# A change to a kernel

A Trainium2 kernel in raw Bass. Each change is traced through the code before it is run; then its result is given, and at the end why.

## The inputs

From the reference program:

~~~python
D_MODEL = 1024
BATCH = 1
SEQ = 256
DEPTH = 2
GRID_W = 64
CTX_LEN = 256
CONV_WIDTH = 512
CONV_K = 31
N_HEADS = 8
QK_DIM = 64
V_DIM = 2 * QK_DIM
ATTN_WIDTH = N_HEADS * V_DIM
QK_COLS = N_HEADS * 2 * QK_DIM
D_FF = 4 * D_MODEL
ROPE_BASE = 10000.0
N_FREQ_AXIS = QK_DIM // 4
Q_BLOCK = 128
EPS = 1e-6
CONV_OFF = 0
Q_OFF = CONV_OFF + 2 * CONV_WIDTH
K_OFF = Q_OFF + QK_COLS
V_OFF = K_OFF + QK_COLS
GATE_OFF = V_OFF + ATTN_WIDTH
IN_COLS = GATE_OFF + 2 * D_MODEL
A_HEAD_DIM = 64
A_Q_HEADS = 8
A_KV_HEADS = 2
WINDOW = 128
ROPE_THETA = 10000.0
B_HEADS = 4
B_HEAD_DIM = 128
B_CONV = 4
B_CHUNK = 64
LRU_WIDTH = D_MODEL
LRU_BLOCKS = 4
LRU_CONV = 4
LRU_C = 8.0
D_FF_2 = 4 * D_MODEL
A_Q_W = A_Q_HEADS * A_HEAD_DIM
A_KV_W = A_KV_HEADS * A_HEAD_DIM
B_W = B_HEADS * B_HEAD_DIM
HYB_SPLITS = (A_Q_W, A_KV_W, A_KV_W, 3 * B_W, B_W, B_HEADS, B_HEADS)
HYB_PROJ = A_Q_W + 2 * A_KV_W + 4 * B_W + 2 * B_HEADS
MIX_W = A_Q_W + B_W
N_HYB = (DEPTH + 1) // 2
N_REC = DEPTH // 2
def setup_inputs(seed=0):
    out = dict(first_inputs(seed))
    for name, value in second_inputs(seed + 1).items():
        if name != "x":
            out[name + "_2"] = value
    return out
def setup_inputs(seed=0):
    import zlib
    import numpy as np
    out = dict(_drawn_inputs(seed))
    spreads = {}
    factors = {'norm1_g': 8.0,
     'b_gate': 8.0,
     'q_norm_g': 8.0,
     'k_norm_g': 8.0,
     'lam_q': 5.13,
     'lam_k': 4.202,
     'attn_norm_g': 8.0,
     'b_dw': 8.0,
     'conv_ln_g': 8.0,
     'conv_ln_b': 8.0,
     'norm2_g': 3.929,
     'hyb_sinks_2': 64.0,
     'hyb_norm_w_2': 23.746,
     'rec_conv_b_2': 3.19,
     'rec_b_a_2': 49.888,
     'rec_b_x_2': 8.0}
    for name, (base, spread) in spreads.items():
        noise = np.random.default_rng([zlib.crc32(name.encode()), seed]).standard_normal(out[name].shape)
        drawn = base * np.exp(spread * noise) if base else spread * noise
        out[name] = __import__('jax').numpy.asarray(drawn.astype(out[name].dtype))
    for name, factor in factors.items():
        out[name] = (out[name] * factor).astype(out[name].dtype)
    return out
~~~

## The kernel

This version passes the check below. Parts that the changes do not touch are left out, as marked.

~~~python
import math
from contextlib import ExitStack, contextmanager
import numpy as np
import concourse.bass as bass
from concourse import mybir
F32 = mybir.dt.float32
F32R = mybir.dt.float32r
ALU = mybir.AluOpType
ACT = mybir.ActivationFunctionType
AX = mybir.AxisListType
P = 128
D = 1024
KT = D // P
SEQ = 256
# ... lines 15 to 34 left out
B_CONV = 4
B_CHUNK = 64
XT3 = 12
PAIRS = 2 * B_HEADS
LEVELS = 6
LRU_BLOCKS = 4
LRU_C = 8.0
CHUNK = 2048
CC = CHUNK // KT
# ... lines 44 to 55 left out
    at, out = 0, {}
# ... lines 57 to 60 left out
COLS, COLS_N = layout([
# ... lines 62 to 79 left out
        at, n = table[name]
# ... lines 81 to 111 left out
def chunk_plan():
    every = range(KT)
    plan = []
    def cols(name, l, c0, n, kts=every, width=CC):
        plan.extend((name, l, kts, range(c, c + width)) for c in range(c0, c0 + n * width, width))
    def mlp(w1, w2, l):
        up = [(w1, l, every, range(CC * s, CC * s + CC)) for s in range(FF_STEPS)]
        down = [(w2, l, range(2 * s, 2 * s + 2), range(D)) for s in range(FF_STEPS)]
# ... lines 120 to 124 left out
    for l in range(DEPTH):
        if l == 0:
            cols("w_ada", l, 0, ADA_FIRST)
        for half in range(2):
            cols("w_in", l, half * CC, 1)
            cols("w_in", l, CONV_W + half * CC, 1)
        cols("w_in", l, D, 4)
        cols("w_in", l, 2 * D, 4)
        cols("w_in", l, 3 * D, 4)
        cols("w_ada", l, ADA_FIRST * CC, ADA_CHUNKS - ADA_FIRST)
        if l + 1 < DEPTH:
            cols("w_ada", l + 1, 0, ADA_FIRST)
        cols("w_conv_out", l, 0, 2, range(CT), 2 * CC)
        cols("w_in", l, 4 * D, 4)
        cols("w_attn_out", l, 0, 4)
        cols("w_in", l, 5 * D, 4)
        cols("w_out", l, 0, 4)
        mlp("w_mlp1", "w_mlp2", l)
    cols("hyb_w_in_2", 0, 0, 11)
# ... lines 144 to 152 stand in the diff
CHUNKS = len(chunk_plan())
WHOLE = [name == "w_ada" for name, *_ in chunk_plan()]
class Tally:
    def __init__(self, eng):
        self.eng, self.n, self.per, self.j = eng, {"g": FIRST_GEMM}, {}, None
        self.last = 0
    def at(self, key, ahead=0):
        v = self.n.get(key, 0) + ahead
        return v if self.j is None or not self.per.get(key) else self.j * self.per[key] + v
    def up(self, key, k=1):
        self.n[key] = self.n.get(key, 0) + k
    def one(self, key):
        self.up(key)
        return 1
    def next(self, key, k=1):
        self.up(key, k)
        return self.at(key)
# ... lines 170 to 183 left out
def build_program(nc, a):
    with ExitStack() as ctx:
# ... lines 186 to 192 left out
        cols = sb("cols", [P, COLS_N])
# ... lines 194 to 200 left out
        small = sb("small", [P, 64])
# ... lines 202 to 243 left out
        gH = place("g_hi", 0, [P, KT, SEQ], F32R)
        gL = place("g_lo", 8, [P, KT, SEQ], F32R)
# ... lines 246 to 255 left out
        cx = place("cx", 68, [P, XT3, SEQ + B_CONV - 1])
        cy = place("cy", 81, [P, XT3, SEQ])
# ... lines 258 to 282 left out
        xr = place("xr", 16, [P, KT, SEQ + B_CONV - 1])
        xc = place("xc", 25, [P, KT, SEQ])
        xcH = place("xc_hi", 33, [P, KT, SEQ], F32R)
        xcL = place("xc_lo", 41, [P, KT, SEQ], F32R)
        ga = place("ga", 49, [P, KT, SEQ])
        gi = place("gi", 57, [P, KT, SEQ])
        gg = place("gg", 65, [P, KT, SEQ])
        gt = place("gt", 73, [P, KT, SEQ])
        g3 = place("g3", 81, [P, KT, SEQ])
        outrow = place("outrow", 64, [P, 2, D])
        def col(name, i=None):
            at, n = COLS[name]
            return cols[:, at:at + n] if i is None else cols[:, at + i:at + i + 1]
# ... lines 296 to 314 left out
        def S(name):
            if name not in sem:
                sem[name] = ctx.enter_context(nc.semaphore(name))
            return sem[name]
# ... lines 319 to 321 left out
        gemm_done = S("gemm_done")
        d_free, a_free = S("d_free"), S("a_free")
# ... lines 324 to 333 left out
        a_ready = S("a_ready")
# ... lines 335 to 338 left out
        conv2 = S("conv2")
# ... lines 340 to 343 left out
        dve_step = S("dve_step")
        exT_ready = S("exT_ready")
        ex_ready = S("ex_ready")
        ff_hi = S("ff_hi")
        ff_ready = S("ff_ready")
        ff_squared = S("ff_squared")
# ... lines 350 to 355 stand in the diff
        gsum = S("gsum")
        h_hi = S("h_hi")
        h_ready = S("h_ready")
        hg_ready = S("hg_ready")
        inv = S("inv")
# ... lines 361 to 376 left out
        o_split = S("o_split")
# ... lines 378 to 406 left out
        var_ready = S("var_ready")
# ... lines 408 to 413 left out
        xc_split = S("xc_split")
# ... lines 415 to 421 left out
        d_before = {}
# ... lines 423 to 437 left out
        def _(sp):
            sp.dma_start(cols[:, :], a["cols"]).then_inc(loaded, 16)
# ... lines 440 to 458 left out
        def _(pe):
# ... lines 460 to 472 left out
            def d_bank():
                if not (t.j is None and t.n.get("d", 0) < DB):
                    pe.wait_ge(d_free, t.at("d", 1 - DB))
# ... lines 476 to 478 left out
            def a_bank():
                if not (t.j is None and t.n.get("a", 0) < AB):
                    pe.wait_ge(a_free, t.at("a", 1 - AB))
                b = DB + t.slot("a", AB)
                t.up("a")
                return psum[:, b, :]
            def product(out, terms, chunk_ends):
                for i, (wh, wl, vh, vl, weights_stay) in enumerate(terms):
                    pair = (lambda w, v: (w, v)) if weights_stay else (lambda w, v: (v, w))
                    mm(out, *pair(wh, vh), start=i == 0, stop=False)
                    low = mm(out, *pair(wl, vh), start=False, stop=False)
                    last = mm(out, *pair(wh, vl), start=False, stop=i == len(terms) - 1)
                if chunk_ends:
                    low.then_inc(chunk_used, 1)
                last.then_inc(gemm_done, 1)
                t.up("g")
            def gemm_T(bank, H, L, T, kts=KT, mts=2, hk=0):
                wh, wl = (w.rearrange("p (k n) -> p k n", k=kts) for w in open_chunk())
                for m in range(mts):
                    out = bank()[:, 0:T]
                    c = slice(m * P, m * P + P)
                    product(out, [(wh[:, k, c], wl[:, k, c], H[:, hk + k, 0:T], L[:, hk + k, 0:T], True)
                                  for k in range(kts)], m == mts - 1)
            def gemm_M(bank, H, L, tts, halfway=None):
                wh, wl = (w.rearrange("p (k n) -> p k n", k=KT) for w in open_chunk())
                for tt in range(tts):
                    if halfway and tt == tts // 2:
                        halfway()
                    out = bank()[:, 0:CC]
# ... lines 508 to 518 stand in the diff
                            hh, lh, hl = (H[:, k, c], wh[:, k, :]), (H[:, k, c], wl[:, k, :]), (L[:, k, c], wh[:, k, :])
                        else:
                            hh, lh, hl = (wh[:, k, c], H[:, k, 0:T]), (wl[:, k, c], H[:, k, 0:T]), (wh[:, k, c], L[:, k, 0:T])
                        mm(out, *hh, start=k == 0, stop=False)
                        low = mm(out, *lh, start=False, stop=False)
                        last = mm(out, *hl, start=False, stop=k == KT - 1)
                        if k == KT - 1:
                            last.then_inc(gemm_done, 1)
                low.then_inc(chunk_used, 1)
                t.up("g", 2)
            def column_sums(src, tiles, T, out, ready):
                for k in range(tiles):
                    if ready:
                        pe.wait_ge(S(ready), t.next(ready))
                    last = mm(out[:, 0:T], ones, src(k), start=k == 0, stop=k == tiles - 1)
# ... lines 534 to 550 left out
            def moved_d():
                pe.wait_ge(d_free, t.at("d"))
            def moved_a():
                pe.wait_ge(a_free, t.at("a"))
            def mlp(T, each=None):
                def up():
                    gemm_T(a_bank, hH_, hL_, T)
                def down(par, each=None):
                    for i in range(2):
                        pe.wait_ge(ff_ready, t.next("ff_ready"))
                    wh, wl = (w.rearrange("p (k n) -> p k n", k=2) for w in open_chunk())
# ... lines 562 to 588 left out
            pe.sem_inc(gemm_done, FIRST_GEMM)
# ... lines 590 to 800 left out
            pe.wait_ge(cy_ready, t.next("cy_ready", XT3))
# ... lines 802 to 807 left out
            for g in range(4):
# ... lines 809 to 811 left out
                for h in range(B_HEADS):
                    src = (qtok if g < 2 else ktok)[:, 4 * (g % 2) + h, :]
# ... lines 814 to 872 left out
            for c in range(SEQ // B_CHUNK):
# ... lines 874 to 878 left out
                b = d_bank()
# ... lines 880 to 883 left out
                b = d_bank()
                for h in range(4):
                    mm(b[:, h * P:h * P + P], cy[:, h, tt * P:tt * P + P], state[:, h, :], start=True, stop=False)
# ... lines 887 to 889 left out
                if c + 1 < SEQ // B_CHUNK:
                    b = d_bank()
# ... lines 892 to 896 left out
            for k in range(KT):
                b = d_bank()
                for tt in range(2):
                    src = (oA if k < 4 else oB)[:, tt, (k % 4) * P:(k % 4) * P + P]
                    last = pe.transpose(b[:, tt * P:tt * P + P], src, ident)
                last.then_inc(turned, t.one("turned"))
            moved_d()
            for c in range(4):
                gemm_T(d_bank, gH, gL, T)
            layer_norm()
            mlp2()
# ... lines 908 to 926 stand in the diff
            pe.wait_ge(x_done, t.next("x_done", 4))
            for g in range(4):
                b = d_bank()
                for k in range(4):
                    last = pe.transpose(b[:, k * P:k * P + P],
# ... lines 932 to 934 left out
        def _(act):
# ... lines 936 to 942 left out
            def next_hi():
                n = t.n.get("chunk", 0) + AHEAD
                if n < CHUNKS and not WHOLE[n]:
# ... lines 946 to 948 left out
                    act.wait_ge(gemm_done, t.at("g", -t.last))
                    f(w_hi[:, s, :], raw[:, s, :], ACT.Copy).then_inc(hi_done, 1)
                t.up("chunk")
            def chunk(tiles, evac=None):
                next_hi()
                t.last = tiles
                for i in range(tiles):
                    t.up("g")
                    if evac:
                        act.wait_ge(gemm_done, t.at("g"))
                        evac(i, a_result())
# ... lines 960 to 966 left out
            def split_hi(dst, src, ready, done):
                act.wait_ge(S(ready), t.next(ready))
                f(dst, src, ACT.Copy).then_inc(S(done), t.one(done))
            def gate_tile(gate, b, bias, T):
# ... lines 971 to 974 left out
                f(g, b[:, 0:T], ACT.Sigmoid, **({"bias": bias} if bias is not None else {})).then_inc(gate_ready, t.one("gate_ready"))
                act.wait_ge(gate_ready, t.at("gate_ready"))
                act.sem_inc(a_free, 1)
            def squares(src, dst, tiles, ready, done):
                for k in range(tiles):
# ... lines 980 to 992 stand in the diff
                        gained(k - 1)
                rms_of(T)
                gained(KT - 2)
                gained(KT - 1)
                for k in range(KT):
                    act.wait_ge(x_scaled, t.next("x_scaled"))
                    for v in range(T // SEQ):
                        c = slice(v * SEQ, v * SEQ + SEQ)
                        last = f(mix[:, k, c], mix[:, k, c], ACT.Identity,
                                 bias=mods[:, l, 3 * KT * which + k, v:v + 1])
                    last.then_inc(y_ready, t.one("y_ready"))
                    split_own(k, T)
# ... lines 1005 to 1007 left out
            def rms_of(T):
                act.wait_ge(sums, t.next("sums"))
                f(root[:, 0:T // QUADS], psum[:, 6, 0:T // QUADS], ACT.Sqrt, bias=eps6,
                  scale=1.0 / D).then_inc(root_ready, t.one("root_ready"))
            def root_of(bank, T, n, eps):
                act.wait_ge(sums, t.next("sums"))
                f(root[:, 0:T], bank[:, 0:T], ACT.Sqrt, bias=eps, scale=1.0 / n).then_inc(root_ready, t.one("root_ready"))
            def mlp(T):
                def up(par):
                    next_hi()
                    t.last = 2
                    for m in range(2):
                        t.up("g")
                        act.wait_ge(gemm_done, t.at("g"))
                        b = a_result()
                        f(ff[:, m, 0:T], b[:, 0:T], ACT.Relu).then_inc(a_free, 1)
                    for m in range(2):
                        act.wait_ge(ff_squared, t.next("ff_squared"))
                        f(ffH[:, par, m, 0:T], ffsq[:, par, m, 0:T], ACT.Copy).then_inc(ff_hi, 1)
# ... lines 1027 to 1041 left out
            f(cond[:, :, 0:2], col("cond").rearrange("p (k v) -> p k v", v=2), ACT.Silu).then_inc(cond_silu, t.one("cond_silu"))
            for l, segs in LAYERS:
                TX, TA = segs * SEQ, SEQ + CTX
                if l == 0:
                    for k in range(KT):
                        act.wait_ge(d_free, k + 1)
# ... lines 1048 to 1070 left out
                def turned_qk(c):
                    to, T = (qT, TX) if c < 4 else (kT, TA)
                    for h in range(2):
                        act.wait_ge(turned, t.next("turned"))
                        f(to[:, 2 * (c % 4) + h, 0:T], a_result()[:, 0:T], ACT.Copy).then_inc(a_free, 1)
                t.n["turned"] = t.n.get("turned", 0) + (KT if l == 0 else HEADS)
                bank = bank_of_qk[l]
                for c in range(8):
# ... lines 1079 to 1081 left out
                    for tt in range(n):
                        t.up("g")
                        act.wait_ge(gemm_done, t.at("g"))
                        f(qs[:, c % 2, tt, :], psum[:, (bank + tt) % DB, 0:CC], ACT.Copy).then_inc(d_free, 1)
                    bank += n
                    act.wait_ge(d_free, bank)
# ... lines 1088 to 1091 left out
                    f(small[:, 16:16 + 4 * n], small[:, 0:4 * n], ACT.Sqrt, bias=eps6, scale=1.0 / QK).then_inc(qk_root, t.one("qk_root"))
                for c in range(4):
                    def keep(tt, b):
                        if c == 3 and tt == 2:
                            root_of(psum[:, 7, :], TX, CONV_W, eps6)
                        f(val[:, tt, c * CC:c * CC + CC], b[:, 0:CC], ACT.Copy).then_inc(a_free, 1)
# ... lines 1098 to 1103 left out
                for m in range(CT):
                    act.wait_ge(z_normed, t.next("z_normed"))
                    f(zsq[:, m, 0:TX], zc[:, m, 0:TX], ACT.Silu, bias=col("conv_ln_b", l * CT + m),
                      scale=col("conv_ln_g", l * CT + m)).then_inc(act_step, t.one("act_step"))
# ... lines 1108 to 1113 left out
                def exps(u):
                    act.wait_ge(nb_ready, t.next("nb_ready"))
                    for c in range(2):
                        last = f(ex[:, u % 3, c, 0:width(u)], psum[:, 2 * (u % 2) + c, 0:width(u)], ACT.Exp,
                                 bias=small[:, 36 + 2 * (u % 2) + c:37 + 2 * (u % 2) + c], scale=q_scale(*units[u], c),
# ... lines 1119 to 1145 left out
                f(ssq[:, 0:len(units)], ssq[:, 0:len(units)], ACT.Sqrt, bias=eps6, scale=1.0 / VD).then_inc(o_root, t.one("o_root"))
                end_stage()
                for half in range(2):
                    chunk(4)
                for c in range(4):
                    chunk(2, lambda i, b: gate_tile(gate_c, b, col("b_gate", l * 16 + 2 * c + i), TX))
                for c in range(4):
                    chunk(2)
                for c in range(4):
# ... lines 1155 to 1163 stand in the diff
            def layer_norm():
                act.wait_ge(sums, t.next("sums"))
                squares(lambda k: xT[:, k, 0:SEQ], lambda k: square[:, k, 0:SEQ], KT, "x_centered", "square_ready")
                root_of(psum[:, 7, :], SEQ, D, eps5)
                end_stage()
            def split_x(d0=None):
                for k in range(KT):
                    if d0 is not None:
                        act.wait_ge(d_free, d0 + k + 1)
                    f(gH[:, k, :], xT[:, k, 0:SEQ], ACT.Copy).then_inc(h_hi, t.one("h_hi"))
# ... lines 1174 to 1178 left out
            split_x(d_before["down", DEPTH - 1])
# ... lines 1180 to 1183 left out
            for c in range(2):
                def silu_z(tt, b):
                    f(zt[:, tt, c * CC:c * CC + CC], b[:, 0:CC], ACT.Silu).then_inc(a_free, 1)
                chunk(2, silu_z)
            t.n["turned"] = t.n["turned"] + HEADS
            for i in range(4):
                act.wait_ge(turned, t.next("turned"))
                f(qaT[:, i, :], a_result()[:, 0:SEQ], ACT.Copy).then_inc(a_free, 1)
            act.wait_ge(turned, t.next("turned"))
            f(kaT[:, :], a_result()[:, 0:SEQ], ACT.Copy).then_inc(a_free, 1)
            for tt in range(2):
                nk = (tt + 1) * P
                act.wait_ge(sw_max, t.next("sw_max"))
                for i in range(8):
                    f(swS[:, i, 0:nk], swS[:, i, 0:nk], ACT.Exp, bias=dsm[:, 72 + i:73 + i],
                      accum_out=dsm[:, 80 + i:81 + i])
                f(dsm[:, 96:104], dsm[:, 88:96], ACT.Exp).then_inc(sw_ready, t.one("sw_ready"))
                for pair in range(4):
                    act.wait_ge(weightsT, t.next("weightsT"))
                    n = 2 * (tt + 1)
                    f(swT[:, 2 * pair:2 * pair + 2, 0:tt + 1, :],
                      a_result()[:, 0:n * P].rearrange("p (v i q) -> p v i q", v=2, i=tt + 1),
                      ACT.Copy).then_inc(a_free, 1)
            act.wait_ge(logits_in, t.next("logits_in"))
            f(dsm[:, 0:8].rearrange("p (t h) -> p t h", t=2),
                     dsm[:, 32:48].rearrange("p (t h) -> p t h", t=2)[:, :, 0:4], ACT.Sigmoid).then_inc(beta_ready, t.one("beta_ready"))
# ... lines 1210 to 1213 left out
            for i in range(XT3):
                act.wait_ge(conv2, t.next("conv2"))
                f(cy[:, i, :], cy[:, i, :], ACT.Silu).then_inc(cy_ready, t.one("cy_ready"))
            act.wait_ge(qk_ssq, t.next("qk_ssq"))
            f(dsm[:, 144:160], dsm[:, 128:144], ACT.Sqrt, bias=eps6).then_inc(qk_root, t.one("qk_root"))
# ... lines 1219 to 1224 left out
            act.wait_ge(ob_ssq, t.next("ob_ssq"))
            f(dsm[:, 200:208], dsm[:, 192:200], ACT.Sqrt, bias=eps6, scale=1.0 / P).then_inc(ob_root, t.one("ob_root"))
            for c in range(4):
                chunk(2)
            layer_norm()
# ... lines 1230 to 1261 stand in the diff
            mlp2()
        @block.vector
        def _(dve):
            t = Tally(dve)
            def end_stage():
# ... lines 1267 to 1270 left out
            tt_, ts, stt = dve.tensor_tensor, dve.tensor_scalar, dve.scalar_tensor_tensor
            def next_lo():
                n = t.n.get("chunk", 0) + AHEAD
                if n < CHUNKS and not WHOLE[n]:
                    s = t.slot("chunk", RAW, AHEAD)
                    dve.wait_ge(hi_done, t.at("split", 1))
                    tt_(w_lo[:, s, :], raw[:, s, :], w_hi[:, s, :].bitcast(F32), ALU.subtract).then_inc(lo_done, 1)
                    t.up("split")
                t.up("chunk")
            def d_result():
                b = t.slot("d", DB)
                t.up("d")
                return psum[:, b, :]
            def chunk(tiles, evac=None):
                next_lo()
                for i in range(tiles):
                    t.up("g")
                    if evac:
                        dve.wait_ge(gemm_done, t.at("g"))
                        evac(i, d_result()).then_inc(d_free, 1)
            def mine():
                dve.wait_ge(d_free, t.at("d"))
            def split_lo(dst, src, hi, ready, done):
                dve.wait_ge(S(ready), t.next(ready))
                tt_(dst, src, hi.bitcast(F32), ALU.subtract).then_inc(S(done), t.one(done))
# ... lines 1296 to 1298 left out
            def set_mods(l, n0, n, sums):
                tt_(mods[:, l, n0:n0 + n, :], sums.rearrange("p (n v) -> p n v", v=2),
                    cols_of("b_ada", l * 48 + n0, n).unsqueeze(2).to_broadcast([P, n, 2]),
                    ALU.add).then_inc(dve_step, t.one("dve_step"))
                dve.wait_ge(dve_step, t.at("dve_step"))
            def set_gain(l, which, done="dve_step"):
                name, at = (("norm1_g", KT), ("norm2_g", 4 * KT))[which]
                stt(gains[:, which, :, :], mods[:, l, at:at + KT, :], 1.0,
                    cols_of(name, l * KT, KT).unsqueeze(2).to_broadcast([P, KT, 2]),
                    ALU.add, ALU.mult).then_inc(S(done), t.one(done))
                dve.wait_ge(S(done), t.at(done))
# ... lines 1310 to 1332 left out
            def mlp(T, add, each=None):
                def sums(par=None, each=None):
                    for m in range(KT):
# ... lines 1336 to 1338 left out
                        dve.wait_ge(gemm_done, t.at("g"))
                        dve.wait_ge(d_free, t.at("d", 1 - KT))
                        add(m, d_result()).then_inc(d_free, 1)
# ... lines 1342 to 1361 left out
            def log1p_exp(e, s, s2, p, relu, out):
                ts(s, e, 2.0, None, ALU.add).then_inc(dve_step, t.one("dve_step"))
# ... lines 1364 to 1386 left out
            for l, segs in LAYERS:
# ... lines 1388 to 1471 left out
                tap = 0
# ... lines 1473 to 1512 left out
                def maxima(u):
                    dve.wait_ge(scores_done, t.next("scores_done"))
                    m, nb = small[:, 32 + 2 * (u % 2):34 + 2 * (u % 2)], small[:, 36 + 2 * (u % 2):38 + 2 * (u % 2)]
                    dve.tensor_reduce(m, psum[:, 2 * (u % 2):2 * (u % 2) + 2, 0:width(u)], AX.X, ALU.max).then_inc(dve_step, t.one("dve_step"))
                    dve.wait_ge(dve_step, t.at("dve_step"))
                    stt(nb, m, -1.0, q_scale(*units[u], 0, 2), ALU.mult, ALU.mult).then_inc(nb_ready, t.one("nb_ready"))
                def weights(u):
# ... lines 1520 to 1523 left out
                    tt_(small[:, b + 1:b + 2], small[:, b + 1:b + 2], lam[:, 0:1], ALU.mult).then_inc(dve_step, t.one("dve_step"))
                    dve.wait_ge(dve_step, t.at("dve_step"))
                    ts(w0, w0, small[:, b:b + 1], None, ALU.mult).then_inc(dve_step, t.one("dve_step"))
                    dve.wait_ge(dve_step, t.at("dve_step"))
                    stt(w0, w1, small[:, b + 1:b + 2], w0, ALU.mult, ALU.add).then_inc(w_ready, t.one("w_ready"))
# ... lines 1529 to 1533 left out
                for i in range(len(units) + 3):
# ... lines 1535 to 1540 left out
                    if i >= 1 and fills_at(i - 1, l, segs):
                        dve.wait_ge(chunk_used, t.n["chunk"])
                        dve.tensor_copy(root[:, 0:CC], psum[:, 5, 0:CC]).then_inc(ada_saved, 1)
# ... lines 1544 to 1574 left out
                for h in range(HEADS):
                    dve.wait_ge(turned, t.next("turned"))
                    b = d_result()
                    dve.tensor_copy(oH[:, h, 0:TX], b[:, 0:TX]).then_inc(dve_step, t.one("dve_step"))
                    dve.wait_ge(dve_step, t.at("dve_step"))
                    tt_(oL[:, h, 0:TX], b[:, 0:TX], oH[:, h, 0:TX].bitcast(F32), ALU.subtract).then_inc(d_free, 1)
# ... lines 1581 to 1583 left out
                for c in range(4):
                    chunk(2)
                    for m in range(2 * c, 2 * c + 2):
# ... lines 1587 to 1590 left out
                        tt_(mix[:, m, 0:TX], mix[:, m, 0:TX], y[:, m, 0:TX], ALU.add).then_inc(mix_ready, t.one("mix_ready"))
# ... lines 1592 to 1601 left out
            def layer_norm(i, g, b):
                mine()
                dve.wait_ge(sums, t.next("sums"))
                for k in range(KT):
                    stt(xT[:, k, 0:SEQ], psum[:, 6, 0:SEQ], -1.0 / D, xT[:, k, 0:SEQ], ALU.mult, ALU.add).then_inc(x_centered, t.one("x_centered"))
# ... lines 1607 to 1610 left out
                for k in range(KT):
                    tt_(xT[:, k, 0:SEQ], xT[:, k, 0:SEQ], root[:, 0:SEQ], ALU.mult).then_inc(dve_step, t.one("dve_step"))
                    dve.wait_ge(dve_step, t.at("dve_step"))
                    last = ts(xT[:, k, 0:SEQ], xT[:, k, 0:SEQ], col(g, i * KT + k), col(b, i * KT + k),
                              ALU.mult, ALU.add)
# ... lines 1616 to 1620 left out
            def mlp2(i):
                split_x()
                dve.wait_ge(h_ready, t.at("h_ready"))
                ts(xT[:, :, 0:SEQ], xT[:, :, 0:SEQ], ALPHA, None, ALU.mult).then_inc(dve_step, t.one("dve_step"))
                dve.wait_ge(dve_step, t.at("dve_step"))
                mlp(SEQ, lambda m, b: tt_(xT[:, m, 0:SEQ], b[:, 0:SEQ], xT[:, m, 0:SEQ], ALU.add))
                mine()
# ... lines 1628 to 1636 stand in the diff
                            if bias:
                                ins = ts(dst[:, i, :], x, wc, col(bias, i), ALU.mult, ALU.add)
# ... lines 1639 to 1647 stand in the diff
                chunk(2, lambda tt, b: dve.tensor_copy(qa[:, tt, c * CC:c * CC + CC], b[:, 0:CC]))
            mine()
            dve.memset(cx[:, :, 0:B_CONV - 1], 0.0).then_inc(qa_in, t.one("qa_in"))
            for c in range(6):
                chunk(2, lambda m, b: dve.tensor_copy(cx[:, 2 * c + m, B_CONV - 1:], b[:, 0:SEQ]))
            for c in range(2):
# ... lines 1654 to 1659 left out
            tt_(v24(dsm[:, 48:56]), v24(dsm[:, 32:48])[:, :, 4:8], dt, ALU.add).then_inc(dve_step, t.one("dve_step"))
# ... lines 1661 to 1667 left out
            for tt in range(2):
# ... lines 1669 to 1673 left out
                for kv in range(A_KV):
                    for j in range(2):
                        dve.wait_ge(scores_done, t.next("scores_done"))
                        b = d_result()
                        stt(
                            sw[:, 2 * j:2 * j + 2, kv, 0:nk], b[:, 0:2 * nk].rearrange("p (i n) -> p i n", i=2),
                            A_DH ** -0.5, mrow, ALU.mult, ALU.add).then_inc(d_free, 1)
                mine()
                dve.tensor_reduce(dsm[:, 64:72], swS[:, :, 0:nk], AX.X, ALU.max).then_inc(dve_step, t.one("dve_step"))
# ... lines 1683 to 1687 left out
                tt_(dsm[:, 88:96], row("sinks"), dsm[:, 72:80], ALU.add).then_inc(sw_max, t.one("sw_max"))
                dve.wait_ge(sw_ready, t.next("sw_ready"))
                tt_(dsm[:, 104:112], dsm[:, 80:88], dsm[:, 96:104], ALU.add).then_inc(dve_step, t.one("dve_step"))
# ... lines 1691 to 1694 left out
                b = d_result()
                tt_(oA[:, tt, :].rearrange("p (v a d) -> p v a d", v=2, a=4),
                                              b.rearrange("p (v a d) -> p v a d", v=2, a=4), r, ALU.mult).then_inc(d_free, 1)
            dve.wait_ge(beta_ready, t.next("beta_ready"))
            dve.wait_ge(soft_exp, t.next("soft_exp"))
            log1p_exp(dsm[:, 56:64], dsm[:, 210:218], dsm[:, 218:226], dsm[:, 226:234], dsm[:, 120:128],
                      dsm[:, 234:242])
            stt(v24(dsm[:, 8:16]), v24(dsm[:, 234:242]), -1.0,
# ... lines 1703 to 1709 stand in the diff
            every = lambda m: m.unsqueeze(1).to_broadcast([P, PAIRS, P])
            quad = lambda b: b.rearrange("p (h n) -> p h n", n=P)
            for to in (qtok, ktok, vtok):
                for tt in range(2):
                    dve.wait_ge(turned, t.next("turned"))
                    b = d_result()
                    dve.tensor_copy(to[:, 4 * tt:4 * tt + 4, :], quad(b)).then_inc(d_free, 1)
            mine()
            tt_(csq[:, :, :], qtok[:, :, :], qtok[:, :, :], ALU.mult).then_inc(dve_step, t.one("dve_step"))
            dve.wait_ge(dve_step, t.at("dve_step"))
            dve.tensor_reduce(dsm[:, 128:136], csq[:, :, :], AX.X, ALU.add).then_inc(dve_step, t.one("dve_step"))
# ... lines 1721 to 1723 left out
            dve.tensor_reduce(dsm[:, 136:144], csq[:, :, :], AX.X, ALU.add).then_inc(qk_ssq, t.one("qk_ssq"))
# ... lines 1725 to 1733 left out
            for g in range(4):
                dve.wait_ge(turned, t.next("turned"))
                b = d_result()
                dve.tensor_copy(
                    cy[:, 4 * (g // 2):4 * (g // 2) + 4, (g % 2) * P:(g % 2) * P + P], quad(b)).then_inc(d_free, 1)
            dve.wait_ge(gsum, t.next("gsum"))
            dve.tensor_copy(dsm[:, 16:32], psum[:, 6, 0:16]).then_inc(dve_step, t.one("dve_step"))
            dve.wait_ge(dve_step, t.at("dve_step"))
            for tt in range(2):
                dve.wait_ge(growed, t.next("growed"))
                b = d_result()
                dve.tensor_copy(expG[:, 4 * tt:4 * tt + 4, :], quad(b)).then_inc(d_free, 1)
            for tt in range(2):
                dve.wait_ge(growed, t.next("growed"))
                b = d_result()
                dve.tensor_copy(bR[:, 4 * tt:4 * tt + 4, :], quad(b)).then_inc(d_free, 1)
# ... lines 1750 to 1756 left out
            dve.tensor_copy(dsm[:, 160:168], dsm[:, 16:24]).then_inc(dve_step, t.one("dve_step"))
# ... lines 1758 to 1776 left out
            for tt in range(2):
# ... lines 1778 to 1781 left out
                tt_(amT[:, r, :], b, bR[:, r, :], ALU.mult).then_inc(d_free, 1)
            for tt in range(2):
# ... lines 1784 to 1786 left out
                stt(qkT[:, r, :], quad(b), P ** -0.5, eDT[:, r, :],
                                                 ALU.mult, ALU.mult).then_inc(d_free, 1)
            mine()
            for tt in range(2):
                q = cy[:, 0:4, tt * P:tt * P + P]
                stt(q, q, P ** -0.5, expG[:, 4 * tt:4 * tt + 4, :], ALU.mult, ALU.mult).then_inc(dve_step, t.one("dve_step"))
# ... lines 1793 to 1802 left out
            for l in range(1, LEVELS):
                tt_(mL[:, :, :], amT[:, :, :], level("levelT", l), ALU.mult).then_inc(level_ready, t.one("level_ready"))
                for tt in range(2):
                    dve.wait_ge(inv, t.next("inv"))
                    b = d_result()
                    dve.tensor_copy(ut[:, 4 * tt:4 * tt + 4, :], quad(b)).then_inc(d_free, 1)
                for to in (tI, tIT):
                    for tt in range(2):
# ... lines 1811 to 1813 left out
                        tt_(to[:, r, :], to[:, r, :], quad(b), ALU.subtract).then_inc(d_free, 1)
# ... lines 1815 to 1817 left out
            for to in (uu, wT):
                for tt in range(2):
                    dve.wait_ge(uw, t.next("uw"))
                    b = d_result()
                    dve.tensor_copy(to[:, 4 * tt:4 * tt + 4, :], quad(b)).then_inc(d_free, 1)
            mine()
            for c in range(SEQ // B_CHUNK):
# ... lines 1825 to 1828 left out
                tt_(vnew[r, tt, :, :], uu[r, 4 * tt:4 * tt + 4, :], quad(b)[r],
                                              ALU.subtract).then_inc(d_free, 1)
                dve.wait_ge(outs, t.next("outs"))
                b = d_result()
                dve.tensor_copy(oB[r, tt, :], b[r, :]).then_inc(d_free, 1)
                if c + 1 < SEQ // B_CHUNK:
                    dve.wait_ge(supd, t.next("supd"))
                    b = d_result()
                    for h in range(B_HEADS):
                        last = stt(state[:, h, :], state[:, h, :],
                                   expG[:, 4 * tt + h, 64 * half + 63:64 * half + 64],
                                   b[:, h * P:h * P + P], ALU.mult, ALU.add)
                    last.then_inc(d_free, 1)
                    mine()
            mine()
# ... lines 1844 to 1847 left out
            dve.tensor_reduce(dsm[:, 192:200], oq, AX.X, ALU.add).then_inc(ob_ssq, t.one("ob_ssq"))
# ... lines 1849 to 1855 left out
            for k in range(KT):
                dve.wait_ge(turned, t.next("turned"))
                b = d_result()
                dve.tensor_copy(gH[:, k, :], b[:, 0:SEQ]).then_inc(dve_step, t.one("dve_step"))
                dve.wait_ge(dve_step, t.at("dve_step"))
                tt_(gL[:, k, :], b[:, 0:SEQ], gH[:, k, :].bitcast(F32), ALU.subtract).then_inc(d_free, 1)
# ... lines 1862 to 1865 left out
            split_x()
            ts(small[:, 48:56], col("rec_lambda"), -1.0, None, ALU.mult).then_inc(dve_step, t.one("dve_step"))
            dve.wait_ge(dve_step, t.at("dve_step"))
            ts(small[:, 32:40], small[:, 48:56], 0.0, None, ALU.max).then_inc(dve_step, t.one("dve_step"))
            dve.wait_ge(dve_step, t.at("dve_step"))
# ... lines 1871 to 1911 stand in the diff
            mlp2(1)
            for g in range(4):
                dve.wait_ge(turned, t.next("turned"))
                dve.tensor_copy(outrow[:, g // 2, 512 * (g % 2):512 * (g % 2) + 512], d_result()).then_inc(out_ready, t.one("out_ready"))
        @block.gpsimd
        def _(pool):
# ... lines 1918 to 1924 left out
            def mlp(T):
                def squared(par):
                    for m in range(2):
                        pool.wait_ge(a_free, t.at("a", 1))
# ... lines 1929 to 1939 left out
            def rotate(dst, tmp, src, cos, sin, half):
                tt_(tmp[0], src[1], sin[0], ALU.mult).then_inc(pool_step, t.one("pool_step"))
                tt_(tmp[1], src[0], sin[1], ALU.mult).then_inc(pool_step, t.one("pool_step"))
                tt_(dst[0], src[0], cos[0], ALU.mult).then_inc(pool_step, t.one("pool_step"))
                tt_(dst[1], src[1], cos[1], ALU.mult).then_inc(pool_step, t.one("pool_step"))
                pool.wait_ge(pool_step, t.at("pool_step"))
            for l, segs in LAYERS:
# ... lines 1947 to 1952 left out
                for c in range(8):
# ... lines 1954 to 1979 left out
                    tt_(qs[:, c % 2, 0:2, :], qs[:, c % 2, 0:2, :], qtmp[:, :, :], ALU.add).then_inc(qk_ready, t.one("qk_ready"))
# ... lines 1981 to 2008 left out
            pool.memset(small[:, 63:64], 0.0).then_inc(masks_in, t.one("masks_in"))
            tt_(qr[:, :, :], qr[:, :, :], qtmp2[:, :, :], ALU.add).then_inc(qa_ready, t.one("qa_ready"))
# ... lines 2011 to 2022 left out
    for name, (at, w) in table.items():
# ... lines 2024 to 2032 left out
def kernel(**inputs):
# ... lines 2034 to 2036 left out
    cols = pack(COLS, COLS_N, {
# ... lines 2038 to 2041 left out
        "hyb_conv": taps(x["hyb_conv_w_2"]), "rec_conv": taps(x["rec_conv_w_2"]),
# ... lines 2043 to 2073 left out
~~~

## The check

Each version is built for the chip and then run in the instruction-level simulator with its race detector on. The run must end, and the outputs must be finite and agree with the reference within bounds. A version can fail by a data race, a semaphore race, a deadlock, NaN or inf, wrong values, a read of memory that it has not written, or a refusal by the build. The simulator fills memory that was never written with NaN and refuses most reads of bytes that still belong to an earlier tile.

## Change 1, to the kernel above

~~~diff
--- before.py
+++ after.py
@@ -144,9 +144,10 @@
     cols("hyb_w_out_2", 0, 0, 4)
     mlp("mlp_w1_2", "mlp_w2_2", 0)
     cols("rec_w_in_2", 0, 0, 4)
+    cols("rec_w_in_2", 0, D, 1)
     plan.append(("rec_w_a_2", 0, None, None))
     plan.append(("rec_w_x_2", 0, None, None))
-    cols("rec_w_in_2", 0, D, 4)
+    cols("rec_w_in_2", 0, D + CC, 3)
     cols("rec_w_out_2", 0, 0, 4)
     mlp("mlp_w1_2", "mlp_w2_2", 1)
     return plan
@@ -350,6 +351,8 @@
         gate_ready = S("gate_ready")
         gate_used = S("gate_used")
         gelu_ready = S("gelu_ready")
+        ga_ready = S("ga_ready")
+        gi_ready = S("gi_ready")
         gg_in = S("gg_in")
         grams = S("grams")
         growed = S("growed")
@@ -508,11 +511,11 @@
                     c = slice(tt * P, tt * P + P)
                     product(out, [(wh[:, k, :], wl[:, k, :], H[:, k, c], L[:, k, c], False) for k in range(KT)],
                             tt == tts - 1)
-            def first_gemm(bank, H, L, T, tokens_out=False):
+            def first_gemm(bank, H, L, T, tokens_out=False, ready="h_ready"):
                 wh, wl = (w.rearrange("p (k n) -> p k n", k=KT) for w in open_chunk())
                 outs = [bank()[:, 0:CC if tokens_out else T] for _ in range(2)]
                 for k in range(KT):
-                    pe.wait_ge(h_ready, t.next("h_ready"))
+                    pe.wait_ge(S(ready), t.next(ready))
                     for m, out in enumerate(outs):
                         c = slice(m * P, m * P + P)
                         if tokens_out:
@@ -908,19 +911,21 @@
             first_gemm(d_bank, gH, gL, T)
             for c in range(3):
                 gemm_T(d_bank, gH, gL, T)
-            pe.wait_ge(xc_split, t.next("xc_split", KT))
-            for bank in (a_bank, a_bank):
+            gemm_T(d_bank, gH, gL, T)
+            for which in range(2):
                 wh, wl = (w.rearrange("p (b n) -> p b n", b=KT) for w in open_chunk())
                 for blk in range(LRU_BLOCKS):
+                    if which == 0:
+                        pe.wait_ge(xc_split, t.next("xc_split", 2))
                     for m in range(2):
                         c = slice(m * P, m * P + P)
-                        product(bank()[:, 0:T], [(wh[:, 2 * blk + k, c], wl[:, 2 * blk + k, c],
-                                                  xcH[:, 2 * blk + k, :], xcL[:, 2 * blk + k, :], True)
-                                                 for k in range(2)], blk == LRU_BLOCKS - 1 and m == 1)
-            for c in range(4):
+                        product(a_bank()[:, 0:T], [(wh[:, 2 * blk + k, c], wl[:, 2 * blk + k, c],
+                                                    xcH[:, 2 * blk + k, :], xcL[:, 2 * blk + k, :], True)
+                                                   for k in range(2)], blk == LRU_BLOCKS - 1 and m == 1)
+            for c in range(3):
                 gemm_T(d_bank, gH, gL, T)
-            pe.wait_ge(o_split, t.next("o_split", KT))
-            for c in range(4):
+            first_gemm(d_bank, xcH, xcL, T, ready="o_split")
+            for c in range(3):
                 gemm_T(d_bank, xcH, xcL, T)
             layer_norm()
             mlp2()
@@ -980,13 +985,15 @@
                     if ready:
                         act.wait_ge(S(ready), t.next(ready))
                     f(dst(k), src(k), ACT.Square).then_inc(S(done), t.one(done))
-            def x_squares(l, d0, T, which):
+            def x_squares(l, d0, T, which, between=None):
                 def gained(k):
                     for v in range(T // SEQ):
                         c = slice(v * SEQ, v * SEQ + SEQ)
                         last = f(mix[:, k, c], xT[:, k, c], ACT.Identity, scale=gains[:, which, k, v:v + 1])
                     last.then_inc(x_gained, t.one("x_gained"))
                 for k in range(KT):
+                    if between and k % 2 == 0:
+                        between()
                     act.wait_ge(d_free, d0 + k + 1)
                     f(square[:, k, 0:T], xT[:, k, 0:T], ACT.Square).then_inc(square_ready, t.one("square_ready"))
                     if 1 <= k < KT - 1:
@@ -1155,9 +1162,7 @@
                     chunk(2, lambda i, b: gate_tile(gate_a, b, col("b_gate", l * 16 + 8 + 2 * c + i), TX))
                     for m in range(2 * c, 2 * c + 2):
                         split_hi(oH[:, m, 0:TX], mix[:, m, 0:TX], "mix_ready", "mix_hi")
-                for c in range(4):
-                    chunk(2)
-                x_squares(l, d_before["w_out", l], TX, 1)
+                x_squares(l, d_before["w_out", l], TX, 1, lambda: chunk(2))
                 mlp(TX)
                 if l + 1 < DEPTH:
                     x_squares(l + 1, d_before["down", l], TA, 0)
@@ -1230,32 +1235,40 @@
             mlp2()
             act.wait_ge(x_done, t.next("x_done"))
             split_x()
-            for c in range(4):
-                chunk(2)
             act.wait_ge(soft_in, t.next("soft_in"))
             f(small[:, 56:64], small[:, 48:56], ACT.Exp, scale=-1.0).then_inc(soft_exp, t.one("soft_exp"))
-            for k in range(KT):
+            for c in range(5):
+                chunk(2)
+            for k in range(KT // 2):
                 split_hi(xcH[:, k, :], xc[:, k, :], "xc_ready", "xc_hi")
-            for g, bias in ((ga, "rec_b_a"), (gi, "rec_b_x")):
-                def sig(i, b):
-                    f(g[:, i, :], b[:, 0:SEQ], ACT.Sigmoid, bias=col(bias, i)).then_inc(a_free, 1)
-                chunk(8, sig)
-            for c in range(4):
-                chunk(2)
-            act.wait_ge(a_free, t.at("a"))
+            def sig(g, bias, done):
+                def evac(i, b):
+                    f(g[:, i, :], b[:, 0:SEQ], ACT.Sigmoid, bias=col(bias, i)).then_inc(S(done), t.one(done))
+                    act.wait_ge(S(done), t.at(done))
+                    act.sem_inc(a_free, 1)
+                return evac
+            for k in range(KT // 2, KT):
+                split_hi(xcH[:, k, :], xc[:, k, :], "xc_ready", "xc_hi")
+            chunk(8, sig(ga, "rec_b_a", "ga_ready"))
+            chunk(8, sig(gi, "rec_b_x", "gi_ready"))
             act.wait_ge(c8_ready, t.next("c8_ready"))
             for k in range(KT):
                 f(gt[:, k, :], ga[:, k, :], ACT.Tanh, scale=small[:, 40 + k:41 + k]).then_inc(tanh_ready, t.one("tanh_ready"))
+            chunk(2)
             for k in range(KT):
                 f(g3[:, k, :], ga[:, k, :], ACT.Exp, scale=small[:, 40 + k:41 + k]).then_inc(a_ready, t.one("a_ready"))
+            chunk(2)
             for k in range(KT):
                 act.wait_ge(var_ready, t.next("var_ready"))
                 f(gt[:, k, :], gt[:, k, :], ACT.Sqrt, scale=-1.0).then_inc(sqrt_ready, t.one("sqrt_ready"))
-            act.wait_ge(gg_in, t.next("gg_in"))
+            chunk(2)
             for k in range(KT):
+                act.wait_ge(gg_in, t.next("gg_in"))
                 f(gg[:, k, :], gg[:, k, :], ACT.Gelu_apprx_tanh).then_inc(gelu_ready, t.one("gelu_ready"))
             for k in range(KT):
                 split_hi(xcH[:, k, :], xc[:, k, :], "hg_ready", "xc_hi")
+            for c in range(4):
+                chunk(2)
             for c in range(4):
                 chunk(2)
             layer_norm()
@@ -1628,9 +1641,9 @@
                 layer_norm(i, "ln2_g", "ln2_b")
             def add_scaled(m, b):
                 return stt(xT[:, m, 0:SEQ], xT[:, m, 0:SEQ], ALPHA, b[:, 0:SEQ], ALU.mult, ALU.add)
-            def causal(src, dst, tiles, w, bias, done):
+            def causal(src, dst, first, tiles, w, bias, done):
                 for tap in range(B_CONV):
-                    for i in range(tiles):
+                    for i in range(first, first + tiles):
                         wc = col(w, i * B_CONV + tap)
                         x = src[:, i, tap:tap + SEQ]
                         if tap == 0:
@@ -1639,9 +1652,9 @@
                             else:
                                 ins = ts(dst[:, i, :], x, wc, None, ALU.mult)
                         else:
-                            dve.wait_ge(dve_step, base + (tap - 1) * tiles + i + 1)
+                            dve.wait_ge(dve_step, base + (tap - 1) * tiles + i - first + 1)
                             ins = stt(dst[:, i, :], x, wc, dst[:, i, :], ALU.mult, ALU.add)
-                        if tap == 0 and i == 0:
+                        if tap == 0 and i == first:
                             base = t.n["dve_step"]
                         ins.then_inc(S(done if tap == B_CONV - 1 else "dve_step"), t.one(done if tap == B_CONV - 1 else "dve_step"))
             for c in range(3):
@@ -1703,7 +1716,7 @@
                      dsm[:, 112:116].unsqueeze(1).to_broadcast([P, 2, 4]), ALU.mult, ALU.mult).then_inc(dve_step, t.one("dve_step"))
             dve.wait_ge(dve_step, t.at("dve_step"))
             end_stage()
-            causal(cx, cy, XT3, "hyb_conv", None, "conv2")
+            causal(cx, cy, 0, XT3, "hyb_conv", None, "conv2")
             t.n["turned"] = t.n["turned"] + 5
             pairs = lambda x: x.rearrange("p (i n) -> p i n", n=P)
             spread = lambda c: c.unsqueeze(2).to_broadcast([P, PAIRS, P])
@@ -1871,41 +1884,71 @@
             tt_(small[:, 48:56], small[:, 48:56], col("rec_lambda"), ALU.max).then_inc(soft_in, t.one("soft_in"))
             dve.memset(xr[:, :, 0:B_CONV - 1], 0.0).then_inc(dve_step, t.one("dve_step"))
             dve.wait_ge(dve_step, t.at("dve_step"))
-            for c in range(4):
+            def keep_xr(c):
                 chunk(2, lambda m, b: dve.tensor_copy(xr[:, 2 * c + m, B_CONV - 1:], b[:, 0:SEQ]))
-            mine()
-            causal(xr, xc, KT, "rec_conv", "rec_conv_b", "xc_ready")
-            for k in range(KT):
+                mine()
+            def xc_low(k):
                 split_lo(xcL[:, k, :], xc[:, k, :], xcH[:, k, :], "xc_hi", "xc_split")
+            def gate_tiles(c):
+                next_lo()
+                for m in range(2):
+                    t.up("g")
+                    dve.wait_ge(gemm_done, t.at("g"))
+                    dve.tensor_copy(gg[:, 2 * c + m, :], d_result()[:, 0:SEQ]).then_inc(gg_in, t.one("gg_in"))
+                    dve.wait_ge(gg_in, t.at("gg_in"))
+                    dve.sem_inc(d_free, 1)
+            keep_xr(0)
+            keep_xr(1)
+            causal(xr, xc, 0, KT // 2, "rec_conv", "rec_conv_b", "xc_ready")
+            keep_xr(2)
+            keep_xr(3)
+            for k in range(KT // 2):
+                xc_low(k)
+            causal(xr, xc, KT // 2, KT // 2, "rec_conv", "rec_conv_b", "xc_ready")
+            gate_tiles(0)
+            for k in range(KT // 2, KT):
+                xc_low(k)
             dve.wait_ge(soft_exp, t.next("soft_exp"))
             log1p_exp(small[:, 56:64], small[:, 0:8], small[:, 8:16], small[:, 16:24], small[:, 32:40],
                       small[:, 24:32])
             ts(small[:, 40:48], small[:, 24:32], -LRU_C, None, ALU.mult).then_inc(c8_ready, t.one("c8_ready"))
             chunk(8)
             chunk(8)
-            for c in range(4):
-                chunk(2, lambda m, b: dve.tensor_copy(gg[:, 2 * c + m, :], b[:, 0:SEQ]))
-            mine()
-            dve.memset(small[:, 0:1], 0.0).then_inc(gg_in, t.one("gg_in"))
+            gate_tiles(1)
+            dve.wait_ge(gi_ready, t.next("gi_ready", KT))
+            tt_(gi[:, :, :], gi[:, :, :], xc[:, :, :], ALU.mult).then_inc(dve_step, t.one("dve_step"))
+            dve.wait_ge(dve_step, t.at("dve_step"))
             dve.wait_ge(tanh_ready, t.next("tanh_ready", KT))
-            dve.wait_ge(a_ready, t.next("a_ready", KT))
-            tt_(gi[:, :, :], gi[:, :, :], xc[:, :, :], ALU.mult).then_inc(dve_step, t.one("dve_step"))
-            dve.wait_ge(dve_step, t.at("dve_step"))
-            tt_(xc[:, :, :], g3[:, :, :], g3[:, :, :], ALU.mult).then_inc(dve_step, t.one("dve_step"))
-            dve.wait_ge(dve_step, t.at("dve_step"))
-            for k in range(KT):
-                stt(gt[:, k, :], xc[:, k, :], 1.0, gt[:, k, :], ALU.add, ALU.mult).then_inc(var_ready, t.one("var_ready"))
-            for k in range(KT):
+            for k in range(KT + 1):
+                if k < KT:
+                    dve.wait_ge(a_ready, t.next("a_ready"))
+                    tt_(xc[:, k, :], g3[:, k, :], g3[:, k, :], ALU.mult).then_inc(dve_step, t.one("dve_step"))
+                if k >= 1:
+                    dve.wait_ge(dve_step, t.at("dve_step", -1 if k < KT else 0))
+                    stt(gt[:, k - 1, :], xc[:, k - 1, :], 1.0, gt[:, k - 1, :], ALU.add, ALU.mult).then_inc(var_ready, t.one("var_ready"))
+            gate_tiles(2)
+            def scanned(k):
                 dve.wait_ge(sqrt_ready, t.next("sqrt_ready"))
                 tt_(gi[:, k, :], gi[:, k, :], gt[:, k, :], ALU.mult).then_inc(dve_step, t.one("dve_step"))
                 dve.wait_ge(dve_step, t.at("dve_step"))
                 dve.tensor_tensor_scan(xc[:, k, :], g3[:, k, :], gi[:, k, :], 0.0, ALU.mult, ALU.add).then_inc(dve_step, t.one("dve_step"))
-                dve.wait_ge(dve_step, t.at("dve_step"))
-            for k in range(KT):
+            def gated(k):
                 dve.wait_ge(gelu_ready, t.next("gelu_ready"))
                 tt_(xc[:, k, :], xc[:, k, :], gg[:, k, :], ALU.mult).then_inc(hg_ready, t.one("hg_ready"))
-            for k in range(KT):
+            def gated_low(k):
                 split_lo(xcL[:, k, :], xc[:, k, :], xcH[:, k, :], "xc_hi", "o_split")
+            for k in range(KT // 2):
+                scanned(k)
+            gate_tiles(3)
+            for k in range(KT // 2, KT):
+                scanned(k)
+                gated(k - KT // 2)
+            dve.wait_ge(dve_step, t.at("dve_step"))
+            for k in range(KT // 2, KT):
+                gated_low(k - KT // 2)
+                gated(k)
+            for k in range(KT // 2, KT):
+                gated_low(k)
             for c in range(4):
                 chunk(2, lambda m, b: add_scaled(2 * c + m, b))
             layer_norm(1, "ln1_g", "ln1_b")
~~~

### Trace

1. What each hunk alters, in order.
 - `chunk_plan`: one gate chunk of `rec_w_in_2` moves ahead of `rec_w_a_2` and `rec_w_x_2`, and three stay after them.
 - New semaphores `ga_ready` and `gi_ready`.
 - PE `first_gemm` takes a `ready` name.
 - PE tail: an extra `gemm_T` before the gates, per-block `xc_split` waits of 2, three gate GEMMs after, then `first_gemm` on `o_split` plus three `gemm_T`.
 - ACT `x_squares` takes `between`, and layer code passes `lambda: chunk(2)` in place of a loop of four.
 - ACT tail: chunk calls, splits, sigmoids, tanh, exp, sqrt and gelu are reordered.
 - DVE `causal` takes `first`; its hyb call passes 0.
 - DVE tail: two half convolutions, `gate_tiles`, and an interleaved scan, gate and split.

2. Plan against PE. The recurrent plan is now in-chunks 0 to 3, gate 4, w_a 5, w_x 6, gates 7 to 9, w_out 10 to 13, then the MLP. PE opens `first_gemm` (0), three `gemm_T` (1 to 3), one `gemm_T` (4), the two-trip `which` loop (5, 6), three `gemm_T` (7 to 9), `first_gemm` (10) and three `gemm_T` (11 to 13). That is 14 chunks, matching the plan. Tiles raised on `gemm_done`: 10 for chunks 0 to 4, 16 for the gates, 6 for 7 to 9 and 8 for w_out, 40 in all.

3. `first_gemm` with `ready="o_split"`. It waits once per k, eight waits against eight `o_split` increments from `gated_low(0..7)`. `split_lo` is the producer in both places. Per-block `xc_split` waits take 2 each over four blocks, again eight, and only while `which == 0`. The counts agree.

4. ACT `x_squares`. `between` runs at k = 0, 2, 4, 6, so four `chunk(2)` calls replace the loop of four. The k = 0 call precedes `act.wait_ge(d_free, d0 + 1)`. At k = 6 its `next_hi` waits for g less 2, the third w_out chunk's tiles; these need bank releases by DVE, and the printed ACT waits before that point ask only for tiles 1 to 6. The order keeps pace, and the call with `between=None` is unchanged.

5. DVE `causal` for the second half, first 4, tiles 4. At tap 0, i = 4, `base = t.n["dve_step"]` is taken before that instruction's own increment. At tap 1, i = 4 the wait is `base + 0 + 0 + 1`, the increment of tap 0 for tile 4. At tap 3, i = 7 it is `base + 8 + 3 + 1 = base + 12`, tap 2 for tile 7. Correct. Each tile's last tap raises `xc_ready`, so ACT's `split_hi` for tiles 0 to 3 is served by the first half.

6. Does ACT's early run of five chunks stall against DVE? ACT's fifth call (chunk 4) waits `gemm_done` at g - 2, the end of chunk 2. PE finishes chunk 2 without any xc result, and DVE's `keep_xr` calls come before `xc_low`, which is what waits for ACT. The `soft_in` wait is met, because DVE raises it ahead of `keep_xr(0)`. No cycle here.

7. The sigmoid evacuation. It increments `ga_ready` or `gi_ready`, waits, then does `act.sem_inc(a_free, 1)`, so the bank is released after the read has completed. The removed `act.wait_ge(a_free, t.at("a"))` protected tanh's read of `ga`; the `ga_ready` wait now does that. DVE reads `gi` after `gi_ready` reaches KT.

8. Gate and scan on DVE. `gate_tiles` raises `gg_in` twice for each of four calls; ACT takes one `gg_in` per k, 8 in all. `gated(0)` follows `scanned(4)`, whose `dve_step` wait covers the scan of tile 3 and everything before it, so xc tile 0 is complete. The final `dve.wait_ge(dve_step, t.at("dve_step"))` covers scans 4 to 7 before `gated(4)`. The write of `xc` as g3 squared follows the `dve_step` wait on `gi*xc`. ACT's overwrite of `gt` by sqrt comes after `var_ready`. These are ordered.

9. DVE chunk calls: `keep_xr` 4, `gate_tiles` 4, `chunk(8)` 2, w_out 4. Total 14, with 40 tiles. This agrees with PE.

10. ACT chunk calls. Do they also make 14? The lines are `for c in range(5): chunk(2)`, two `chunk(8, ...)`, then single `chunk(2)` after tanh, after exp and after sqrt: 5 + 2 + 3 = 10, which is chunks 0 to 9. After the `"hg_ready"` splits come an added `for c in range(4): chunk(2)` and the kept `for c in range(4): chunk(2)`, and only then `layer_norm()`. That makes 8 calls for the four w_out chunks and 18 in all. The old code had 4 + 2 + 4 + 4 = 14. Four calls and 8 tiles are surplus.

11. What a surplus call does. `chunk` runs `next_hi`, sets `t.last = 2` and raises g by 2. `next_hi` holds `act.wait_ge(gemm_done, t.at("g", -t.last))` when `n < CHUNKS` and the chunk is not `w_ada`. Let G be the count at the end of chunk 9. Call i of the eight waits for G + 2i - 2. For i = 0 this is G - 2, for i = 4 it is G + 6, for i = 5 it is G + 8, which the four w_out chunks supply. For i = 6 it is G + 10.

12. Who supplies G + 9 and G + 10? After w_out PE enters `layer_norm()` and then `mlp2()`, where the next counted tiles are. The low halves of the MLP operands come from DVE's split of the normalised xT. DVE's normalisation multiplies by `root`, which ACT writes in its own `layer_norm`, through `root_of`. ACT is still in front of that, waiting for G + 10. PE needs DVE, DVE needs ACT, and ACT needs PE.

13. Could the guard skip that wait? The MLP adds its up and down chunks, `FF_STEPS` of each, which is D_FF / CC = 16 if the step covers 256 columns. Call 6 stands two chunks into these 32, so `n < CHUNKS` holds unless `AHEAD` is about 30; the constant's line is left out, but 30 split slots of 2048 floats would need about 240 KiB per partition for one buffer, above the 224 KiB active. Even with the wait skipped, ACT's g would be 8 too high in `mlp`: `up` would ask for tile counts that PE reaches only after `ff_ready` work depending on ACT. The cycle remains either way.

14. Ranking. Steps 2 to 9 leave no earlier fault in the printed lines. The surplus loop of step 10 is certain on every schedule, since ACT's instruction stream is in program order and the semaphore cannot reach the value asked for. The forecast is a deadlock at the last recurrent layer norm, before any output is written.

Verdict before the run: it deadlocks (chance of passing: 3 in 100).

### Result

The version deadlocked.

~~~text
DeadlockException: Deadlock detected!
simulate(): machine quiescent with 38 timeline(s) still parked — deadlock:
  Core 0: PE waits for ACT, ACT waits for SP, SP waits for PE.
  The program has branches, so an instruction said to be still to come may never run.
  Core 0: PE is stuck at I-10069 (Matmult, kernel.py:536): square_ready (Sem119) is 48 and must be >= 49. ACT I-12872 (Activation, ke
~~~

## Trying a fix

Steps 10 to 12 found it. PE's `square_ready` wait, 48 against 49, is the last layer norm's first square, behind ACT's surplus `chunk(2)` calls. ACT is reported waiting for SP, so likely parked at a chunk load inside `next_hi`; the message is cut. One loop must go.

~~~diff
--- before.py
+++ after.py
@@ -1270,6 +1270,4 @@
             for c in range(4):
                 chunk(2)
-            for c in range(4):
-                chunk(2)
             layer_norm()
             mlp2()
~~~

ACT then makes 5 + 2 + 3 + 4 = 14 chunk calls with 40 tiles, as PE and DVE do, and reaches `layer_norm()` with its count in step. Everything ahead of the removed loop keeps its order, and the failing run already went through it without a reported race. The remaining risk is a fault in the last MLP or in the values, which the deadlock would have hidden. A pass is likely. Chance of passing: 88 in 100.

The patched version passed the check.

The run confirms that removing the second four-call loop lets the kernel finish and agree with the reference; the patched version was not run on a chip. The patch cures the fault and gives up no part of the change. The first try's "the last layer norm's first square" is wrong: the 49th belongs to the norm after w_out, and another follows in `mlp2`. Its place for ACT, "inside `next_hi`", was a guess at left-out lines.

## Why change 1 failed

The rule is from the code: ACT's queue runs in program order, and in this stretch, on the way to the `layer_norm()` after w_out, it must make as many `chunk` calls as PE opens chunks. Before the change the loops of this stretch kept that count, 4 + 2 + 4 + 4 against the plan's 14.

Each surplus call also runs `next_hi`, which prepares chunks that belong to the MLP. The message has ACT waiting for SP and SP for PE, so the cycle closed through the weight loader. That SP was waiting for ring slots that PE had yet to free is inferred, since those lines are left out. Which surplus call parks is not named.

The cycle lies in the kernel's own semaphores, so a chip should hang as well (not run).

The trace in hindsight. The forecast of a deadlock was right, and step 10 decided it.

Step 12 misplaces the park: "ACT is still in front of that, waiting for G + 10" and "PE needs DVE, DVE needs ACT". The message has PE waiting directly for ACT's `square_ready`, ACT for SP, and SP for PE.

Step 4 says the k = 6 call waits for "the third w_out chunk's tiles". The count before that call is six tiles past the base; less 2 it is four, the end of the second chunk.

Step 6 names only `xc_low` as waiting for ACT; each `keep_xr` also waits for ACT's `hi_done`, through `next_lo`. Its conclusion stands.

Step 14 puts the deadlock at "the last recurrent layer norm". The 49th `square_ready` belongs to the first of the two, the one after w_out; the second comes inside `mlp2`.

Step 13 rested on `AHEAD` and `FF_STEPS`, left out. The result settles that no guard saves the surplus calls; its claim about a skipped wait stays not run.

To carry over. When a change adds, drops or moves per-chunk calls on any engine's queue, count them on every engine against the chunk plan, and include the waits inside the prefetch helper, which can reach the weight loader as well as the matmul counter.
